# A change to a kernel

A Trainium2 kernel in raw Bass. Each change is traced through the code before it is run; then its result is given, and at the end why.

## The inputs

From the reference program:

~~~python
D_MODEL = 1024
BATCH = 1
SEQ = 256
DEPTH = 1
SSD_INNER = 2 * D_MODEL
SSD_HEAD_DIM = 64
SSD_HEADS = SSD_INNER // SSD_HEAD_DIM
SSD_GROUPS = 8
SSD_HEADS_PER_GROUP = SSD_HEADS // SSD_GROUPS
SSD_STATE = 128
SSD_CONV = 4
SSD_CHUNK = 128
SSD_CONV_DIM = SSD_INNER + 2 * SSD_GROUPS * SSD_STATE
SC_WIDTH = D_MODEL
SC_KERNEL = 3
N_EXPERTS = 64
TOP_K = 8
N_EXPERT_GROUPS = 8
TOPK_EXPERT_GROUPS = 4
D_EXPERT = 256
ROUTED_SCALE = 2.5
MOE_BLOCK = 128
LN_EPS = 1e-5
RMS_EPS = 1e-5
ALPHA = (2.0 * DEPTH) ** 0.25
BETA = (8.0 * DEPTH) ** -0.25
_IN_SIZES = (SSD_INNER, SSD_CONV_DIM, SSD_HEADS, SC_WIDTH, SC_WIDTH, SC_WIDTH, D_MODEL, D_MODEL)
IN_COLS = int(sum(_IN_SIZES))
IN_SPLITS = [int(v) for v in np.cumsum(_IN_SIZES)[:-1]]
DEPTH_2 = 2
HEAD_DIM = 64
FOX_HEADS = 8
FOX_WIDTH = FOX_HEADS * HEAD_DIM
POOL_GROUPS = 4
POOL_WINDOWS = (2, 4, 8, 16)
POOL_WIDTH = D_MODEL - FOX_WIDTH
POOL_GROUP_DIM = POOL_WIDTH // POOL_GROUPS
Q_BLOCK = 128
DECAY_LORA = 64
def setup_inputs(seed=0):
    out = dict(first_inputs(seed))
    for name, value in second_inputs(seed + 1).items():
        if name != "x":
            out[name + "_2"] = value
    return out
def setup_inputs(seed=0):
    import zlib
    import numpy as np
    out = dict(_drawn_inputs(seed))
    spreads = {}
    factors = {'ssd_conv_b': 8.0,
     'ssd_D': 7.569,
     'ssd_norm_w': 2.861,
     'hy_q_gain_2': 4.024,
     'hy_k_gain_2': 4.089,
     'rw_k_k_2': 6.462,
     'rw_ln_b_2': 6.932}
    for name, (base, spread) in spreads.items():
        noise = np.random.default_rng([zlib.crc32(name.encode()), seed]).standard_normal(out[name].shape)
        drawn = base * np.exp(spread * noise) if base else spread * noise
        out[name] = __import__('jax').numpy.asarray(drawn.astype(out[name].dtype))
    for name, factor in factors.items():
        out[name] = (out[name] * factor).astype(out[name].dtype)
    return out
~~~

## The kernel

This version passes the check below. Parts that the changes do not touch are left out, as marked.

~~~python
from contextlib import ExitStack
import numpy as np
import concourse.bass as bass
from concourse import mybir
from concourse.alu_op_type import AluOpType as ALU
ACT = mybir.ActivationFunctionType
F32 = mybir.dt.float32
F32R = mybir.dt.float32r
BF16 = mybir.dt.bfloat16
I32 = mybir.dt.int32
AX = mybir.AxisListType.X
P = 128
T = 256
D = 1024
ALPHA = 2.0 ** 0.25
TILE = 128
SLOT = 16 * TILE
RING = 7
NARROW = 4
RING_KB = 10
HI_KB = RING_KB + 8 * RING
HIS = 3
AREA = HI_KB + 8 * HIS
N_EXPERTS = 64
FIXED = 6
MORE = (68, 76, 84, 92, 8, 48)
# ... lines 27 to 31 left out
        self.flag, self.limit, self.after, self.items, self.adds = flag, limit, after, [], 0
class Queue:
# ... lines 34 to 37 left out
        self.flags = None
    def into(self):
        return self.open[-1].items if self.open else self.items
    def do(self, after, emit):
        count = self.side if self.open else self.main
        for b in self.open:
            b.adds += 1
        count.count += 1
        self.into().append((tuple(flat(after)), emit, count, 1))
        return (count, count.count)
# ... lines 48 to 52 left out
        self.flags = (tuple(flat(after)), row)
        self.items.append(("flags",))
    def branch(self, flag, limit, after=()):
# ... lines 56 to 86 left out
    def act(self, after, out, in_, func=ACT.Copy, **kw):
        return self.do(after, lambda e: e.activation(out, in_, func, **kw))
    def tt(self, after, out, a, b, op):
        return self.do(after, lambda e: e.tensor_tensor(out, a, b, op=op))
    def ts(self, after, out, a, s1, op0, s2=None, op1=ALU.bypass, **kw):
        return self.do(after, lambda e: e.tensor_scalar(out, a, s1, s2, op0=op0, op1=op1, **kw))
    def stt(self, after, out, a, s, b, op0, op1):
        return self.do(after, lambda e: e.scalar_tensor_tensor(out, a, s, b, op0=op0, op1=op1))
    def copy(self, after, out, a):
        return self.do(after, lambda e: e.tensor_copy(out, a))
# ... lines 97 to 100 left out
    def mm(self, after, *calls):
        def emit(e):
            for out, lhsT, rhs, start, stop in calls:
                ins = e.matmul(out, lhsT, rhs, start=start, stop=stop, skip_group_check=True)
            return ins
        return self.do(after, emit)
# ... lines 107 to 121 left out
        self.t, self.free = t, []
# ... lines 123 to 126 left out
        self.index, self.key, self.tiles, self.split = index, key, tiles, split
        self.done = []
class Core:
# ... lines 130 to 150 left out
        return self.nc.alloc_sbuf_tensor_at(name, list(shape), dt, offset=self.base + int(kb * 1024))
    def load(self, out, in_, after=(), queue=None):
# ... lines 153 to 157 left out
        self.sp.append((list(flat(after)), lambda e: e.dma_start(out, in_).then_inc(load.sem, 16)))
# ... lines 159 to 184 left out
class Stream:
    def __init__(self, core, plan, wts, experts):
        self.core, self.experts = core, experts
# ... lines 188 to 192 left out
        at = [RING_KB + 8 * i for i in range(RING)] + [AREA + k for k in MORE] + [HI_KB + 8 * i for i in range(HIS)]
        self.raw = [core.buf(f"wraw{i}", kb, [P, SLOT]) for i, kb in enumerate(at)]
        self.lo = [core.buf(f"wlo{i}", kb, [P, SLOT], F32R) for i, kb in enumerate(at[:RING])]
        self.hi = [core.buf(f"whi{i}", HI_KB + 8 * i, [P, SLOT], F32R) for i in range(HIS)]
        self.before = [()] * len(at)
        sems = [Count(f"ring{i}", core.sem(f"ring{i}")) for i in range(len(at))]
        user = [None] * len(at)
        hi_user = [None] * HIS
        at = turn = wide = nsplit = 0
# ... lines 202 to 243 left out
        _, place, part, group = s.key
# ... lines 245 to 260 left out
    def split(self, s, engine=None):
        core, last = self.core, s.hi_prev
        engine = engine or self.lo_engines[s.index % len(self.lo_engines)]
        s.lo = self.lo[s.place]
        a = core.act.act([s.landed, last.done if last else []], s.hi[:, 0:s.n], s.raw[:, 0:s.n])
        b = engine.tt([a], s.lo[:, 0:s.n], s.raw[:, 0:s.n], s.hi[:, 0:s.n].bitcast(F32), ALU.subtract)
        s.ready = [a, b]
    def take(self, key):
        s = self.slots[self.next]
        assert s.key == key, (s.key, key)
        self.next += 1
        self.issue(s.index + len(self.raw))
        self.look(s, self.lead - self.late)
        return s
# ... lines 275 to 280 left out
    def ahead(self, upto, engine=None, now=None):
# ... lines 282 to 291 left out
GROUPS_OF = {"f": [], "s": [], "p": [], "q": []}
for kind, size, number in (("f", 2, FIXED // 2), ("s", 1, SOLO), ("p", 2, (N_EXPERTS - FIXED - SOLO - 4 * QUAD) // 2), ("q", 4, QUAD)):
    first = sum(len(g) for gs in GROUPS_OF.values() for g in gs)
    GROUPS_OF[kind] = [tuple(range(p, p + size)) for p in range(first, first + size * number, size)]
FLAGS = [g for gs in GROUPS_OF.values() for g in gs]
KINDS = {kind: iter(gs) for kind, gs in GROUPS_OF.items()}
GROUPS = [next(KINDS[k]) for k in "fffqsqsqsqpqsqssqsqsppppppq"]
ROUNDS = {1: 2, 2: 4, 4: 3}
PARAMS = []
def param(name, n):
    at = sum(k for _, k in PARAMS)
# ... lines 303 to 305 left out
C_CONVW = param("ssd_conv_w", 128)
# ... lines 307 to 310 left out
C_LN1G = param("ln1_g", 8)
# ... lines 312 to 328 left out
C_KA = param("rw_k_a", 8)
C_RK = param("rw_r_k", 8)
NPAR = sum(k for _, k in PARAMS)
def plan():
    out = []
    def add(key, tiles, split=True):
        out.append((key, tiles, split))
    def pair(key, mat, m0, nk=8, split=True):
# ... lines 337 to 352 left out
    for what, mat, m0 in (("sc_b", "w_in", 6176), ("sc_out", "w_sc_out", 0), ("gb", "w_in", 10272)):
# ... lines 354 to 377 left out
        for half in range(2):
# ... lines 379 to 382 left out
    def across(key, mat, m0, split=True):
        for half in range(2):
            add((key, half), [(mat, P * k, m0 + P * m) for k in range(4 * half, 4 * half + 4) for m in range(4)], split)
    def ffn(n):
        for m in range(22):
            add(("gate_up", n, m), [(f"{w}{n}", P * k, P * m) for k in range(8) for w in ("ffn_gate", "ffn_up")])
        tiles = [(f"ffn_down{n}", P * k, P * m) for m in range(8) for k in range(22)]
# ... lines 390 to 401 left out
    for i, k0 in enumerate((4, 6, 0, 2)):
# ... lines 403 to 455 left out
def layer(S, keys, x, evac, banks, nk=8, steps=2, half=None):
    K = S.core
    hi, lo, ready = x
    mts = {}
    mine = {}
    for key in keys:
        tiles = list(enumerate(S.find(key).tiles))
        n = len(tiles) // 2
        mine[key] = tiles if half is None else tiles[n * half:n * (half + 1)]
        for _, (mat, _, m0) in mine[key]:
            mts.setdefault((mat, m0), len(mts))
    for key in keys:
        s = S.find(key) if half else S.take(key)
        nt = len(mine[key])
        for n, (t, (mat, k0, m0)) in enumerate(mine[key]):
            mt, k = mts[mat, m0], k0 // P
            pairno, odd = divmod(mt, 2)
            first, last = k == 0 and odd == 0, k == nk - 1
# ... lines 474 to 494 left out
    for _ in main:
        for _ in range(per):
# ... lines 497 to 502 left out
    for _ in gen:
        for _ in range(n - 1):
# ... lines 505 to 511 left out
        for _ in gen:
            pass
def halves(ap):
    return ap.rearrange("p (i t) -> p i t", i=2)
def split_x(K, xh, xl, k, x32, after, eng=None):
# ... lines 517 to 521 left out
        self.K, self.bank, self.eps = K, bank, eps
# ... lines 523 to 527 left out
        self.done = self.K.pe.mm([ready, b.free if first else []], *[
            (b[:, i:i + 1], tile[:, P * i:P * (i + 1)], self.K.c["mean"][:, 0:1], first and i == 0, last) for i in range(2)])
# ... lines 530 to 534 left out
        K, b = self.K, self.bank
        t = K.act.act([self.done, self.early], self.cols, b[:, 0:2], ACT.Sqrt, bias=K.par[:, C_EPS + self.eps:C_EPS + self.eps + 1])
        b.free = [t]
        return K.dve.recip([t], self.cols, self.cols)
    def row(self, t):
        K, b = self.K, self.bank
        t = K.pe.mm([t, b.free], *[(b[:, P * i:P * (i + 1)], self.cols[:, i:i + 1].to_broadcast([P, P]), K.c["ident"][:, :], i == 0, True) for i in range(2)])
        return b[:, 0:T], t
def layer_norm(K, src, ready, sq, bm, bv, sq_free, out, dst=None, mean=None, gain=None):
    dst = dst or src
    made = []
# ... lines 546 to 557 left out
        bm.free = [made]
    if gain:
        _, gmean, bg, tile, spare = gain
        a = K.dve.ts([t, gmean[1]], spare, bm[:, 0:T], gmean[0], ALU.mult)
        a = K.dve.stt([a, tg], tile, bg[:, 0:T], 1.0 / D, spare, ALU.mult, ALU.subtract)
        bm.free, bg.free = [made, a], [a]
# ... lines 564 to 573 left out
    bv.free = [late[7][1]]
# ... lines 575 to 577 left out
def modulation(K, S, i, share=False):
# ... lines 579 to 595 left out
        K.prod_free = [t]
# ... lines 597 to 600 left out
        K.mod_ready[j] = K.dve.stt([t, K.t_par], K.mod[:, j:j + 1], K.acc[:, j:j + 1], plus, K.par[:, C_BADA + j:C_BADA + j + 1], ALU.add, ALU.add)
def first_block(K, S):
    pe, act, dve, pool = K.pe, K.act, K.dve, K.pool
    B = K.banks
# ... lines 605 to 612 left out
    K.csil = csil = K.buf("csil", A + 64, [P, D])
# ... lines 614 to 624 left out
    K.scr = K.buf("scr", A + 115, [P, D], BF16)
# ... lines 626 to 629 left out
    K.prod = K.buf("prod", A + 96, [P, D])
    K.prod_free, K.prod_also = [], []
    t_x = K.load(xf[:, :, :], K.ins["xT"].rearrange("p (j t) -> p j t", t=T))
    setup(K)
    par, t_par, ident = K.par, K.t_par, K.c["ident"]
    K.t_csil = K.load(csil[:, :], K.ins["c"].to_broadcast([P, D]))
    S.issue(1)
    t_mask = K.load(mask[:, :], K.cst("mask"), queue=act)
    K.t_csil = act.act([K.t_csil], csil[:, :], csil[:, :], ACT.Silu)
# ... lines 639 to 641 left out
    made = [dve.tt([t], xf[:, j, :], xf[:, j, :], B[0][:, 0:T], ALU.subtract) for j in range(8)]
    mods = [modulation(K, S, j, True) for j in range(8)]
    S.lead = 1
# ... lines 645 to 655 left out
    for j in range(8):
# ... lines 657 to 667 left out
        tiles = [(B[m // 2][:, T * (m % 2):T * (m % 2 + 1)], slice(TILE * m, TILE * (m + 1))) for m in range(16)]
        for m, (o, w) in enumerate(tiles):
            first = j == 0 and m % 2 == 0
            pe.mm([s.ready[0], h_ready[j], made if m == 0 else t_r if m == 14 else []],
                  (o, s.hi[:, w], h_hi[:, j, :], first, False), (o, s.hi[:, w], h_lo[:, j, :], False, False))
        done = [pe.mm([s.ready], (o, s.lo[:, w], h_hi[:, j, :], False, j == 7)) for o, w in tiles]
# ... lines 674 to 676 left out
        B[i].free = [act.act([done[2 * i + 1], K.prod_free], ch[:, 2 * i:2 * i + 2, :], halves(B[i][:, :]))]
# ... lines 678 to 680 left out
        b.free = [dve.tt([done[9 + 2 * i], B[i].free], o, halves(b[:, :]), o, ALU.mult)]
# ... lines 682 to 688 left out
    def steps_dt():
# ... lines 690 to 707 left out
        t1 = dve.ts([t, ta], dA[:, :], d, K.small[0:32, 0:1], ALU.mult, -1.0, ALU.mult)
        t2 = dve.fill([t], z2, 0.0)
# ... lines 710 to 713 left out
        tt = pe.tr([t3, K.t_cst, b.free], ident,
                   *[(b[:, 32 * i:32 * (i + 1)], d[:, P * i:P * (i + 1)]) for i in range(2)],
                   *[(b[:, 64 + 32 * i:96 + 32 * i], Acs[:, P * i:P * (i + 1)]) for i in range(2)])
        t4 = dve.copy([tt], dtT[:, :, :], b[:, 0:64].rearrange("p (i h) -> p i h", i=2))
        t5 = dve.copy([tt], AcsT[:, :, :], b[:, 64:128].rearrange("p (i h) -> p i h", i=2))
        b.free = [t4, t5]
# ... lines 720 to 725 left out
        for made, o, t in late:
            made.append(act.act([t], o, o, ACT.Silu))
        late.clear()
    def conv(dst, tile0, made):
        def evac(pairno, bank, done):
            t, js = [], (2 * pairno, 2 * pairno + 1)
            src = [bank[:, T * i:T * (i + 1)] for i in range(2)]
            for i, j in enumerate(js):
                f = tile0 + j
                t.append(act.act([done, t_par], dst[:, j, :], src[i], ACT.Identity, bias=par[:, C_CONVB + f:C_CONVB + f + 1],
                                 scale=par[:, C_CONVW + 96 + f:C_CONVW + 97 + f]))
# ... lines 737 to 752 left out
    def ssd():
# ... lines 754 to 772 left out
        def decay(n):
# ... lines 774 to 777 left out
            for j in range(2):
                te.append(act.act([tr, E_free.get(n - 2)], E[:, r, j, 0:T], bank[:, T * j:T * (j + 1)], ACT.Relu, scale=-1.0,
                                  bias=AcsT[:, 0, h0 + j:h0 + j + 1]))
                te.append(act.act([tr, E_free.get(n - 2)], E[:, r, j, T:384], bank[:, T * j + P:T * (j + 1)], ACT.Relu,
                                  scale=-1.0, bias=AcsT[:, 1, h0 + j:h0 + j + 1]))
# ... lines 783 to 847 left out
        for _ in range(later):
# ... lines 849 to 870 left out
    def evac_gb(i):
        def evac(_, bank, done):
            q = i % 2
            t = act.act([done, gate_free[q]], gate[:, q, :, :], halves(bank[:, :]), ACT.Tanh, scale=0.5)
            t2 = pool.ts([t], gate[:, q, :, :], gate[:, q, :, :], 0.5, ALU.mult, 0.5, ALU.add)
            o = yb[:, 2 * i:2 * i + 2, :]
            t2 = pool.tt([t2, yb_made[2 * i]], o, o, gate[:, q, :, :], ALU.mult)
# ... lines 878 to 881 left out
    def evac_ga(i):
        def evac(_, bank, done):
            o = ga[:, 2 * i:2 * i + 2, :]
            t = act.act([done, yb_made], o, halves(bank[:, :]), ACT.Tanh, scale=0.5)
            t2 = pool.ts([t], o, o, 0.5, ALU.mult, 0.5, ALU.add)
# ... lines 887 to 897 left out
    K.prod, K.prod_also = K.buf("prod2", A + 44, [P, D]), y_made
# ... lines 899 to 904 left out
    def evac_z(g):
        def evac(_, bank, done):
            q, y = g % 2, xs[:, 2 * g:2 * g + 2, :]
            t = act.act([done, tz_free[q]], tz[:, q, :, :], halves(bank[:, :]), ACT.Silu)
            t2 = dve.tt([t, y_made], y, y, tz[:, q, :, :], ALU.mult)
            tz_free[q] = [t2]
            g_made.append(t2)
            sq_made[g] = act.act([t2, sq_free[q]], sqz[:, q, :, :], y, ACT.Square)
# ... lines 913 to 921 left out
    def roots(n):
        o, b = r8[:, 4 * n:4 * n + 4, :], ms[n]
        t = act.act([st["ms"], y_made], o, b[:, 0:8].rearrange("p (g i) -> p g i", i=2), ACT.Sqrt, scale=4.0, bias=par[:, C_EPS:C_EPS + 1])
        b.free = [t]
# ... lines 926 to 928 left out
    def norm_y(groups):
        def lo(f, i, a):
            yn_free[i] = [a, dve.tt([a], y_lo[:, f, :], yn[:, i, :], y_hi[:, f, :].bitcast(F32), ALU.subtract)]
            y_ready.append(yn_free[i])
        late = None
        for g in groups:
# ... lines 935 to 939 left out
            for i in range(2):
                f = 2 * g + i
                t = dve.stt([t_b, g_made[g], yn_free[i]], yn[:, i, :], xs[:, f, :], par[:, C_NORM + f:C_NORM + f + 1],
                            b[:, T * (g % 2):T * (g % 2 + 1)], ALU.mult, ALU.mult)
                made.append(t)
                if late:
                    lo(*late)
# ... lines 947 to 949 left out
        lo(*late)
# ... lines 951 to 983 left out
    x1 = K.buf("x1", A + 40, [P, 8, T])
# ... lines 985 to 989 left out
    t_xa = act.act([t_xa], xa[:, :, :], xa[:, :, :], ACT.Copy, scale=ALPHA)
    v_ready = []
    def evac_o(pairno, bank, done):
        for i in range(2):
            j = 2 * pairno + i
            v_ready.append(dve.stt([done, t_xa, K.mod_ready[16 + j]], v[:, j, :], bank[:, T * i:T * (i + 1)],
                                   K.mod[:, 16 + j:17 + j], xa[:, j, :], ALU.mult, ALU.add))
        return v_ready[-2:]
    gains, scale = par[:, C_LN1G:C_LN1G + 8], K.mod[:, 32:40]
# ... lines 999 to 1003 left out
    ln_mean, ln_two = K.small[:, 16:18], K.small[:, 18:20]
    ln = dict(w_sq=w_sq, w_v=w_v, bs=bs, mean=ln_mean, two=ln_two)
    def prepare_mean():
        b = B[6]
        t = pe.mm([b.free], (b[:, 0:16], K.c["mean"][:, :], par[:, C_LN1G:C_LN1G + 16], True, True))
        b.free = st["ln"] = [dve.do([t], lambda e: e.tensor_reduce(ln_mean, b[:, 0:16].rearrange("p (n j) -> p n j", n=2), AX, ALU.add))]
        t = dve.ts([st["ln"]], b0[:, :], par[:, C_LN1B:C_LN1B + 8], ln_mean[:, 1:2], ALU.subtract)
        t1 = dve.tt([t], two8[:, 0, :], b0[:, :], b0[:, :], ALU.mult)
        t2 = dve.tt([t], two8[:, 1, :], b0[:, :], gains, ALU.mult)
        st["ln"] = [t1, t2, dve.fill([], w_sq[:, :, 0], 1.0 / D), dve.stt([], w_sq[:, :, 1], gains, 1.0 / D, gains, ALU.mult, ALU.mult),
                    dve.fill([], w_v[:, :, 0], 1.0 / D), dve.ts([], w_v[:, :, 1], gains, 1.0 / D, ALU.mult),
                    dve.ts([t2], w_v[:, :, 2], two8[:, 1, :], 1.0 / D, ALU.mult), dve.tt([t, K.mod_ready[32:40]], bs[:, :], b0[:, :], scale, ALU.mult)]
    def prepare_two():
        b = B[7]
        t = pe.mm([st["ln"], b.free], (b[:, 0:16], K.c["mean"][:, :], two8[:, :, :].rearrange("p n j -> p (n j)"), True, True))
        t = dve.do([t], lambda e: e.tensor_reduce(ln_two, b[:, 0:16].rearrange("p (n j) -> p n j", n=2), AX, ALU.add))
        b.free = [t]
# ... lines 1021 to 1033 left out
        S.before[i] = m_ready
    S.late = 0
    return v, t_m, t_v, ln
def moe(K, S, v, t_m, t_v, ln, norm):
    pe, act, dve = K.pe, K.act, K.dve
    B, A, R = K.banks, AREA, AREA + 56
    par, ident = K.par, K.c["ident"]
# ... lines 1041 to 1045 left out
    x1 = K.buf("x1", A + 40, [P, 8, T])
# ... lines 1047 to 1049 left out
    hs_hi = K.buf("hs_hi", A + 65, [P, 2, T], F32R)
    hs_lo = K.buf("hs_lo", A + 115, [P, 2, T], F32R)
# ... lines 1052 to 1055 left out
    balpha = K.buf("ln_balpha", A + 67, [P, 8])
# ... lines 1057 to 1063 left out
    for j in range(8):
        t_d.append(dve.tt([t_m], v[:, j, :], v[:, j, :], bm[:, 0:T], ALU.subtract))
        if j == 0:
            a = dve.copy([t_v], vc[:, :, 0:3], bv[:, 0:6].rearrange("p (i n) -> p i n", i=2))
            bv.free = [a]
        if j in (1, 2):
            o = vc[:, :, j]
            a = dve.stt([a], o, mean, (ln["mean"][:, 0:1], ln["two"][:, 1:2])[j - 1], o, ALU.mult, ALU.subtract)
            if j == 1:
                t_nm = a
    bm.free = [t_d]
# ... lines 1075 to 1083 left out
    def some_e(n):
        for j in range(len(e_made), n):
            e_made.append(dve.stt([t_nm, t_d[j]], h2[:, j, :], v[:, j, :], par[:, C_LN1G + j:C_LN1G + j + 1], bn[:, 0:T], ALU.mult, ALU.add))
    t_alpha = dve.ts([], balpha[:, :], par[:, C_LN1B:C_LN1B + 8], ALPHA, ALU.mult)
    some_e(4)
    a = dve.copy([t_sq], sc[:, :, 0:2], bs[:, 0:4].rearrange("p (i n) -> p i n", i=2))
    bs.free = [a]
    t_r = act.act([a], r, var, ACT.Sqrt, bias=par[:, C_EPS:C_EPS + 1])
    t = dve.tt([t_gb], w, nm, nm, ALU.mult)
    a = dve.tt([a, t], gg, gg, w, ALU.subtract)
# ... lines 1094 to 1096 left out
    a = dve.stt([a], gg, ngb, -2.0, gg, ALU.mult, ALU.add)
    a = dve.tt([a], gg, gg, r, ALU.mult)
    a = act.act([a], r1, gg, ACT.Sqrt, bias=ln["two"][:, 0:1])
    early = act.act([t_r], K.small[:, 20:21], ln["two"][:, 0:1], ACT.Sigmoid)
    some_e(8)
    bn.free = e_made
# ... lines 1103 to 1108 left out
    for j in range(8):
        t = act.act([t_r1, t_sq], q[:, j, :], b1[:, 0:T], ACT.Identity, scale=ln["bs"][:, j:j + 1], bias=K.mod[:, 24 + j:25 + j])
        a = dve.stt([t_rr], h2[:, j, :], h2[:, j, :], K.mod[:, 32 + j:33 + j], brr[:, 0:T], ALU.mult, ALU.mult)
        h2_ready.append(dve.tt([a, t], h2[:, j, :], h2[:, j, :], q[:, j, :], ALU.add))
    b1.free, brr.free = [t], [a]
    for j in range(8):
        t_hi.append(act.act([h2_ready[j]], h2_hi[:, j, :], h2[:, j, :]))
    s = S.take("router")
# ... lines 1117 to 1133 left out
    M = K.buf("M", R + 4, [P, 2, 64], BF16)
# ... lines 1135 to 1137 left out
    G = K.buf("G", R + 5, [P, 2, 64])
    Gs = K.buf("Gs", R + 5.5, [P, 2, 2, 64], F32R)
    rm = K.buf("rm", R + 6.5, [P, 2, 64])
    rmT = K.buf("rmT", R + 7, [64, T], BF16)
    flags = K.buf("flags", R + 7.5, [1, len(GROUPS)], I32)
# ... lines 1143 to 1148 left out
    Pi = K.buf("Pi", R + 2.5, [64, 64])
    Pib = K.buf("Pib", R + 2.75, [64, 64], BF16)
    rmTu = K.buf("rmTu", R + 3, [64, T], BF16)
    kc = K.buf("kc", R + 3.75, [64, 2])
    cb = K.buf("cb", R + 3.875, [64, 2], BF16)
    GT = K.buf("GT", R, [64, T])
    t_sig = act.act([t], sig[:, :, :], halves(b[:, 0:P]), ACT.Sigmoid)
    b.free = [t_sig]
    t = dve.copy([K.t_late], tri[:, :], K.c["tri"])
    t_bf = [t, dve.fill([], ones[:, :], 1.0), dve.copy([K.t_cst], one_of[:, :], ident[0:64, 0:64])]
    def split_h2(n):
        for j in range(len(h2_split), n):
            h2_split.append([t_hi[j], dve.tt([t_hi[j]], h2_lo[:, j, :], h2[:, j, :], h2_hi[:, j, :].bitcast(F32), ALU.subtract)])
    bias = K.c["router_bias"]
    split_h2(4)
    t = dve.tt([t_sig, K.t_late], bi[:, :, :], sig[:, :, :], bias.unsqueeze(1).to_broadcast([P, 2, 64]), ALU.add)
    t = [dve.do([t], lambda e, i=i, g=g: e.max(out=g8[:, 8 * i + g, :], in_=bi[:, i, 8 * g:8 * g + 8]))
# ... lines 1166 to 1168 left out
    both = [slice(8 * i, 8 * i + 8) for i in range(2)]
    other = [gs[:, a].unsqueeze(1).to_broadcast([P, 8, 8]) for a in both]
    one = [gs[:, a].unsqueeze(2).to_broadcast([P, 8, 8]) for a in both]
    t1 = [dve.tt([t], eq[:, a, :], other[i], one[i], ALU.is_equal) for i, a in enumerate(both)]
    t2 = [dve.tt([t], gt[:, a, :], other[i], one[i], ALU.is_gt) for i, a in enumerate(both)]
    before = K.c["before"].rearrange("p (g h) -> p g h", g=8)
    t1 = [dve.tt([t1[i]], eq[:, a, :], eq[:, a, :], before, ALU.mult) for i, a in enumerate(both)]
    t = [dve.tt([t1[i], t2[i]], gt[:, a, :], gt[:, a, :], eq[:, a, :], ALU.add) for i, a in enumerate(both)]
    t = dve.do([t], lambda e: e.tensor_reduce(cnt[:, :], gt[:, :, :], AX, ALU.add))
    t = dve.ts([t], cnt[:, :], cnt[:, :], 4.0, ALU.is_ge, -1e30, ALU.mult)
    t = [dve.tt([t], bm[:, i, :].rearrange("p (g h) -> p g h", g=8), bi[:, i, :].rearrange("p (g h) -> p g h", g=8),
                cnt[:, a].unsqueeze(2).to_broadcast([P, 8, 8]), ALU.add) for i, a in enumerate(both)]
    t = [dve.do([t[i]], lambda e, i=i: e.max(out=mx[:, i, :], in_=bm[:, i, :])) for i in range(2)]
    t = [dve.do([t[i]], lambda e, i=i: e.match_replace(out=mr[:, i, :], in_to_replace=mx[:, i, :], in_values=bm[:, i, :], imm_value=-2e30))
         for i in range(2)]
    t_M = [dve.tt([t[i]], M[:, i, :], mr[:, i, :], bm[:, i, :], ALU.is_lt) for i in range(2)]
    hs_ready = []
    st = {}
    def evac_gate(_, bank, done):
        st["g"] = act.act([done], hs[:, :, :], halves(bank[:, :]), ACT.Silu)
        return [st["g"]]
    def evac_up(_, bank, done):
        t = dve.tt([done, st["g"]], hs[:, :, :], halves(bank[:, :]), hs[:, :, :], ALU.mult)
        for i in range(2):
            hs_ready.append(split_x(K, hs_hi, hs_lo, i, hs[:, i, :], [t]))
# ... lines 1194 to 1196 left out
    for n, b in enumerate((B[4], B[5], B[6], B[2])):
        i, q = divmod(n, 2)
        t = pe.tr([b.free, h2_ready], ident, *[(b[:, P * f:P * (f + 1)], h2[:, 4 * q + f, P * i:P * (i + 1)]) for f in range(4)])
        o = slice(512 * q, 512 * (q + 1))
        t1 = act.act([t], n_hi[:, i, o], b[:, :])
        t2 = dve.tt([t1], n_lo[:, i, o], b[:, :], n_hi[:, i, o].bitcast(F32), ALU.subtract)
        b.free = [t2]
        n_made.append(t2)
# ... lines 1205 to 1213 left out
    free = {"xg0": [], "xg1": [], "sg": [hs_ready], "hm": [hs_ready]}
    made = {}
    def onehot(g, j, q):
        n = len(g)
        w = P // n
        made["P"] = dve.tt([made["rm"], K.t_late, free.get(f"P{q}")], Pm[:, q, :, :].rearrange("p i (e s) -> p i e s", e=n),
                           made["places"][:, :, g[0]:g[0] + n].unsqueeze(3).to_broadcast([P, 2, n, w]),
                           iota[:, w * j:w * (j + 1)].unsqueeze(1).unsqueeze(1).to_broadcast([P, 2, n, w]), ALU.is_equal)
    def gather(q):
        out = []
        for half in range(2):
# ... lines 1225 to 1229 left out
            out.append(act.act([t], o, src) if half == 0 else dve.copy([t], o, src))
            b.free = [out[-1]]
        made[f"xg{q}"] = out
    def places(g, j, q, z):
        n = len(g)
        w = P // n
        b = B[7]
        t = pe.mm([b.free, t_rm, made["P"], t_G, t_bf],
                  *[(b[w * e:w * (e + 1), 0:T], one_of[:, g[e]:g[e] + 1].to_broadcast([64, w]), rmT[:, :], True, True) for e in range(n)],
                  *[(b[:, T:T + 2 * n], Pm[:, q, i, :], Gs[:, i, :, g[0]:g[0] + n], False, i == 1) for i in range(2)])
        free[f"P{q}"] = [t]
        a = dve.ts([t, K.t_late, free.get(f"PT{z}")], PT[z], b[:, 0:T], K.c[f"slot{n}"][:, j:j + 1], ALU.is_equal)
        c = dve.do([t, free.get(f"gc{q}"), free.get("junk")],
                   lambda e: e.tensor_tensor_reduce(junk[:, 0:2 * n], b[:, T:T + 2 * n], K.c[f"of{n}"], 1.0, 0.0, ALU.mult, ALU.add,
                                                    gc[:, q:q + 1]))
        free["junk"] = [c]
        b.free = [a, c]
        made[f"PT{z}"], made[f"gc{q}"] = a, c
    def up(b, q, ws):
        n = len(ws) // 2
        w = P // n
        for half in range(2):
            calls = []
            for k in range(4 * half, 4 * half + 4):
                for e in range(n):
                    calls.append((b[w * e:w * (e + 1), :], xg[:, q, k, w * e:w * (e + 1)],
                                  ws[n * half + e].raw[:, 512 * (k % 4):512 * (k % 4 + 1)], k == 0, k == 7))
            mine = ws[n * half:n * (half + 1)]
            t = pe.mm([b.free if half == 0 else [], made[f"xg{q}"], [s.ready for s in mine]], *calls)
            for s in mine:
                s.done.append(t)
        free[f"xg{q}"] = [t]
        made["up"] = t
    def middle(b, q):
        t = act.act([made["up"], free.get("sg")], sg[:, :], b[:, 0:T], ACT.Silu)
        t = dve.stt([t, made[f"gc{q}"], free.get("hm")], hm[:, :], sg[:, :], gc[:, q:q + 1], b[:, T:2 * T], ALU.mult, ALU.mult)
        b.free = free["sg"] = free[f"gc{q}"] = [t]
        made["hm"] = t
    def turn(b):
        t = pe.tr([b.free, made["hm"]], ident, *[(b[:, P * k:P * (k + 1)], hm[:, P * k:P * (k + 1)]) for k in range(2)])
        free["hm"] = [t]
        t = act.act([t, free.get("hmT")], hmT[:, :, :], b[:, 0:T].rearrange("p (k s) -> p k s", k=2))
        b.free = [t]
        made["hmT"] = t
    def down(q, ws):
        out, w = [], P // len(ws)
        for n in range(2):
            b, o = B[5 + n], slice(512 * n, 512 * (n + 1))
            t = pe.mm([b.free, made["hmT"], [s.ready for s in ws]],
                      *[(b[w * e:w * (e + 1), :], hmT[:, k, w * e:w * (e + 1)], s.raw[:, D * k + 512 * n:D * k + 512 * (n + 1)],
                         k == 0, k == 1) for k in range(2) for e, s in enumerate(ws)])
            a = act.act([t, free[f"y{q}"]], y_hi[:, q, o], b[:, :])
            a = dve.tt([a], y_lo[:, q, o], b[:, :], y_hi[:, q, o].bitcast(F32), ALU.subtract)
            b.free = [a]
            out.append(a)
        for s in ws:
            s.done.append(t)
        free["hmT"] = [t]
        made[f"y{q}"] = out
    def combine(q, z):
        calls = []
        for m in range(8):
            o = acc[m // 2][:, T * (m % 2):T * (m % 2 + 1)]
            for y in (y_hi, y_lo):
                calls.append((o, y[:, q, P * m:P * (m + 1)], PT[z], False, False))
# ... lines 1295 to 1301 stand in the diff
                *[(bc[0:64, P + 64:P + 65], M[:, i, :], ones[:, 0:1], False, i == 1) for i in range(2)])
    own = K.c["own"]
    t_rm = dve.tt([t_c], rmU[:, :, :], halves(bc[:, 0:P]), M[:, :, :], ALU.mult)
    made["rm"], made["places"] = t_rm, rmU
    onehot(GROUPS[0], 0, 0)
    t1 = dve.tt([t_c], kb[:, :], bc[0:64, P:P + 64], K.c["bump"][0:64, :], ALU.add)
    t2 = dve.tt([t_c], kc[:, 0:1], bc[0:64, P + 64:P + 65], own[0:64, 0:1], ALU.add)
    t3 = dve.copy([t_c], cb[:, 0:1], bc[0:64, P + 64:P + 65])
    t4 = dve.copy([K.t_late], cb[:, 1:2], own[0:64, 1:2])
    bc.free = [t1, t2, t3, t_rm]
    t = dve.tt([t_M], G[:, :, :], sig[:, :, :], M[:, :, :], ALU.mult)
    t1 = dve.stt([t1, t2], tie[:, :], kb[:, :], kc[:, 0:1], K.c["upto"][0:64, :], ALU.is_equal, ALU.mult)
    t = dve.do([t], lambda e: e.tensor_reduce(gsum[:, :], G[:, :, :], AX, ALU.add))
    t1 = dve.stt([t1], kb[:, :], kb[:, :], kc[:, 0:1], tie[:, :], ALU.is_gt, ALU.add)
    t = dve.recip([t], gsum[:, :], gsum[:, :])
    t1 = dve.do([t1], lambda e: e.tensor_reduce(kc[:, 1:2], kb[:, :], AX, ALU.add))
    t_G = [dve.ts([t], G[:, i, :], G[:, i, :], gsum[:, i:i + 1], ALU.mult, 2.5, ALU.mult) for i in range(2)]
    t_Pi = dve.ts([t1, K.t_late], Pi[:, :], iota[0:64, 0:64], kc[:, 1:2], ALU.is_equal)
    t_Pib = dve.copy([t_Pi], Pib[:, :], Pi[:, :])
    drain(layer(S, ["sh_up"], (h2_hi, h2_lo, h2_split), evac_up, [B[1]]))
    S.before[RING + 4] = S.before[RING + 5] = [hs_ready]
    s_down = S.take("sh_down")
    free["y0"] = free["y1"] = [n_made, h2_split]
    gather(0)
    t_row = row(bq, t_r, r)
    t = pe.tr([bg.free, t_G], ident, *[(bg[0:64, P * i:P * (i + 1)], G[:, i, :]) for i in range(2)])
    t_G = bg.free = [dve.copy([t], GT[:, :], bg[0:64, 0:T])]
    t = pe.tr([bu.free, t_rm], ident, *[(bu[0:64, P * i:P * (i + 1)], rmU[:, i, :]) for i in range(2)])
    t_rmT = bu.free = [dve.copy([t], rmTu[:, :], bu[0:64, 0:T])]
    t = pe.mm([bc.free, t_Pib, t3, t4], (bc[0:1, 0:64], cb[:, 1:2], Pib[:, :], True, True), (bc[0:1, 64:P], cb[:, 0:1], Pib[:, :], False, True))
    t1 = dve.copy([t], order[:, :], bc[0:1, 0:64])
# ... lines 1333 to 1351 stand in the diff
        at = [f.stop, o.stop]
        t_flags.append(dve.do([t2], lambda e, f=f, n=len(kind[0]), o=o: e.tensor_reduce(
            flags[:, o], K.small[0:1, f].rearrange("p (g e) -> p g e", e=n), AX, ALU.max)))
    t_x1 = []
    for j in range(8):
        a = dve.stt([t_row], x1[:, j, :], v[:, j, :], par[:, C_LN1G + j:C_LN1G + j + 1], bq[:, 0:T], ALU.mult, ALU.mult)
# ... lines 1358 to 1373 stand in the diff
        q, r = i % 2, 1 - i % 2
        then = GROUPS[i + 1] if i + 1 < len(GROUPS) else None
        if i:
            wu = [S.take(("expert", p, half, g)) for half in range(2) for p in g]
            up(B[4], q, wu)
        if then:
            onehot(then, 0, r)
# ... lines 1381 to 1388 stand in the diff
            places(then, 0, r, r)
        wd = [S.take(("expert", p, 2, g)) for p in g]
        down(q, wd)
        flag = FLAGS.index(g)
        before = dict(free), [list(flat(b.free)) for b in B]
        for j in range(1, ROUNDS[len(g)]):
            for queue in (pe, act, dve):
                queue.branch(flag, P // len(g) * j, made["acc"] if j > 1 else [])
            onehot(g, j, q)
            gather(q)
            places(g, j, q, 2)
            up(B[7], q, wu)
            middle(B[7], q)
            turn(B[5])
            down(r, wd)
            combine(r, 2)
        for j in range(1, ROUNDS[len(g)]):
            for queue in (pe, act, dve):
                queue.close()
        for k, tokens in before[0].items():
            free[k] = list(dict.fromkeys(flat([free[k], tokens])))
        for b, tokens in zip(B, before[1]):
            b.free = list(dict.fromkeys(flat([b.free, tokens])))
    combine(q, q)
    v3 = K.buf("v3", A + 16, [P, 8, T])
    sq3 = K.buf("sq3", A + 32, [P, 8, T])
    x2 = K.buf("x2", A + 40, [P, 8, T])
    v_ready, x2_ready = [], []
    for j in range(8):
        v_ready.append(dve.stt([made["acc"], t_x1, K.mod_ready[40 + j]], v3[:, j, :], acc[j // 2][:, T * (j % 2):T * (j % 2 + 1)],
                               K.mod[:, 40 + j:41 + j], x1[:, j, :], ALU.mult, ALU.add))
        acc[j // 2].free = [v_ready[-1]]
    def out_x2(j, t):
        x2_ready.append(act.act([t], x2[:, j, :], v3[:, j, :], ACT.Identity, bias=par[:, C_LN2B + j:C_LN2B + j + 1],
                                scale=par[:, C_LN2G + j:C_LN2G + j + 1]))
        if j % 2:
            norm.pair(j // 2, x2, x2_ready[j - 1:], after)
    after = [made["acc"]] + [s.done for s in S.user[RING:]]
    S.ahead(S.next + HIS, K.pool)
    layer_norm(K, v3, v_ready, sq3, B[4], B[5], [made["acc"]], out_x2)
    return x2, x2_ready, after, norm
def layer_across(S, keys, x, evac, banks):
    K = S.core
    hi, lo, ready = x
    mine = [banks[(K.turn + i) % len(banks)] for i in range(2)]
    K.turn += 2
    for n, key in enumerate(keys):
        s = S.take(key)
        for q in range(4):
            k = 4 * n + q
            w = slice(512 * q, 512 * (q + 1))
            first, last = k == 0, k == 4 * len(keys) - 1
            for i in range(2):
                b, t = mine[i], slice(P * i, P * (i + 1))
                after = [s.ready, ready[k], b.free if first else []]
                if s.split:
                    tok = K.pe.mm(after, (b[:, :], hi[:, k, t], s.hi[:, w], first, False), (b[:, :], lo[:, k, t], s.hi[:, w], False, False),
                                  (b[:, :], hi[:, k, t], s.lo[:, w], False, last))
                else:
                    tok = K.pe.mm(after, (b[:, :], hi[:, k, t], s.raw[:, w], first, last))
# ... lines 1449 to 1453 left out
class Rms:
    def __init__(self, K, total, sq, r=None, gain=None, hi=None, lo=None):
        self.K, self.total, self.sq, self.r, self.gain, self.hi, self.lo = K, total, sq, r, gain, hi, lo
        self.ready = [None] * 8
        self.done = []
    def pair(self, n, x, ready, after=(), eng=None):
        K = self.K
        for j in (2 * n, 2 * n + 1):
            if self.hi is None:
                break
            c = K.par[:, self.gain + j:self.gain + j + 1]
            a = K.act.act([ready, after], self.hi[:, j, :], x[:, j, :], ACT.Copy, scale=c)
            b = K.dve.stt([a], self.lo[:, j, :], x[:, j, :], c, self.hi[:, j, :].bitcast(F32), ALU.mult, ALU.subtract)
# ... lines 1467 to 1472 left out
        self.done = [t] if eng is K.pool else [self.done, t]
    def sums(self):
        o = self.total[:, 0, :]
        self.done = [self.K.pool.tt(self.done, o, o, self.total[:, 1, :], ALU.add)]
    def finish(self, bank, parts):
        root = InverseRoot(self.K, bank, 1)
        for n, p in enumerate(parts):
# ... lines 1480 to 1485 left out
        bank.free = [t]
        return t, cols
def log1p_exp(dve, act, u, p, z, z2, t):
# ... lines 1489 to 1495 left out
    for c in (15, 13, 11, 9, 7, 5, 3):
        t = dve.stt([t], p, p, 2.0 / c, z2, ALU.add, ALU.mult)
    t = dve.stt([t], p, p, 2.0, z, ALU.add, ALU.mult)
# ... lines 1499 to 1504 left out
def fox(K, S, x2, x2_ready, after, norm, out):
    pe, act, dve, pool = K.pe, K.act, K.dve, K.pool
    B, A = K.banks, AREA
    par, ident = K.par, K.c["ident"]
# ... lines 1509 to 1519 left out
    small = K.buf("f_small", A + 69.25, [P, 8, 6])
    lg = K.buf("lg", A + 70, [P, 2, 2, 384])
    at = K.buf("at", A + 76, [P, 2, T])
# ... lines 1523 to 1534 left out
    h = (norm.hi, norm.lo, norm.ready)
# ... lines 1536 to 1549 left out
    def evac_f(_, bank, done):
        t = dve.tt([done, st["r"]], f[:, 0, :], bank[0:8, 0:T], r[0:8, :], ALU.mult)
        st["f"] = act.act([t], f[:, 0, :], f[:, 0, :], ACT.Identity, bias=par[0:8, C_FB:C_FB + 1])
        return [t]
    def steps_c():
        x, w, p, z, z2 = (f[:, i, :] for i in range(5))
        t = dve.stt([st["f"]], w, x, -1.0, x, ALU.mult, ALU.min)
        for t in log1p_exp(dve, act, w, p, z, z2, t):
            yield
        t = dve.stt([t], w, x, 0.0, p, ALU.min, ALU.subtract)
        t = dve.do([t, dve.fill([], z2, 0.0)], lambda e: e.tensor_tensor_scan(c[:, :], w, z2, 0.0, ALU.add, ALU.add))
        t2 = dve.ts([t], nc[:, :], c[:, :], -1.0, ALU.mult)
        for _ in range(4):
            yield
        b = B[7]
        tt = pe.tr([t, b.free], ident, *[(b[:, 8 * i:8 * (i + 1)], c[:, P * i:P * (i + 1)]) for i in range(2)])
        t3 = dve.copy([tt], cT[:, :, :], b[:, 0:16].rearrange("p (i h) -> p i h", i=2))
        b.free = [t3]
        st["c"] = [t2, t3]
# ... lines 1569 to 1571 left out
    def evac_qk(half):
        def evac(pairno, bank, done):
            j = 4 * half + 2 * pairno
            t = dve.tt([done, st["r"]], q[:, j:j + 2, :], halves(bank[:, :]), twice, ALU.mult)
# ... lines 1576 to 1592 left out
    def qk_norm():
# ... lines 1594 to 1597 left out
        t = act.act([t], r16[:, :], b[0:16, 0:T], ACT.Sqrt, bias=par[0:16, C_QKE:C_QKE + 1])
        b.free = [t]
        t_r = dve.recip([t], r16[:, :], r16[:, :])
        yield
        for j in range(4):
# ... lines 1603 to 1607 left out
            for m in range(2):
                n = j + 4 * m
                col = (C_QG, C_KG)[m]
                out.append(dve.stt([t, q_made[n]], q[:, n, :], q[:, n, :], par[:, col:col + 1], b[:, T * m:T * (m + 1)], ALU.mult, ALU.mult))
# ... lines 1612 to 1616 left out
    def attention():
        spans = ((0, P, 0), (P, 384, 1))
        p_made = {}
        def scores(j):
# ... lines 1621 to 1629 left out
            for e in range(2):
                h_, l = 2 * j + e, lg[:, j % 2, e, :]
                m = small[:, h_, :]
                made = []
                for a, z, i in spans:
                    made.append(dve.stt([t, st["c"], t_neg, lg_free.get((j - 2, e))], l[:, a:z], B[3 + e][:, a:z], cT[:, i, h_:h_ + 1],
# ... lines 1636 to 1638 left out
                for a, z, i in spans:
                    t2 = dve.do([made[i]], lambda e_, l=l, a=a, z=z, i=i, m=m: e_.tensor_reduce(m[:, i:i + 1], l[:, a:z], AX, ALU.max, negate=True))
                    sums.append(act.act([t2], l[:, a:z], l[:, a:z], ACT.Exp, bias=m[:, i:i + 1], accum_out=m[:, 2 + i:3 + i]))
                t2 = dve.recip([sums], m[:, 4:6], m[:, 2:4])
                p_made[j, e] = [dve.ts([t2], l[:, a:z], l[:, a:z], m[:, 4 + i:5 + i], ALU.mult) for a, z, i in spans]
# ... lines 1644 to 1651 left out
        def values(j):
            b = B[5]
            t = pe.mm([p_made[j, 0], p_made[j, 1], v_made, b.free],
                      *[(b[64 * e:64 * (e + 1), P * i:T], v[:, i, P * j + 64 * e:P * j + 64 * (e + 1)], pT[:, e, T * i:(T, 384)[i]], i == 0, i == 1)
                        for i in range(2) for e in range(2)])
            pT_free[:] = [t]
            m = j % 2
            t = dve.tt([t, og_made[j], at_free[m]], at[:, m, :], b[:, 0:T], og[:, j, :], ALU.mult)
            b.free = [t]
            cat_ready[j] = at_free[m] = split_x(K, cat_hi, cat_lo, j, at[:, m, :], [t])
# ... lines 1662 to 1665 left out
        for j in range(4):
            turn(j)
            yield
            values(j)
# ... lines 1670 to 1672 left out
    def evac_v(i, bank, done):
        v_made[i] = act.act([done, st["rT"]], v[:, i, :], bank[:, :], ACT.Copy, scale=st["cols"][:, i:i + 1])
        return [v_made[i]]
    u_made = [None] * 2
    def evac_u(i, bank, done):
        u_made[i] = act.act([done, st["rT"]], u[:, i, :], bank[:, :], ACT.Copy, scale=st["cols"][:, i:i + 1])
        return [u_made[i]]
    def evac_og(pairno, bank, done):
        o = og[:, 2 * pairno:2 * pairno + 2, :]
        t = dve.tt([done, st["r"]], o, halves(bank[:, :]), twice, ALU.mult)
        a = act.act([t], o, o, ACT.Tanh, scale=0.5)
# ... lines 1684 to 1700 left out
    def mixed():
        s = S.take("pool")
        for g in range(4):
            b = dense[K.turn % 3]
            K.turn += 1
            wh, wl = s.hi[:, P * g:P * (g + 1)], s.lo[:, P * g:P * (g + 1)]
            t = pe.mm([s.ready, pl_ready[g], b.free], (b[:, 0:T], wh, pl_hi[:, g, :], True, False), (b[:, 0:T], wh, pl_lo[:, g, :], False, False),
                      (b[:, 0:T], wl, pl_hi[:, g, :], False, True))
            if g == 3:
                s.done.append(t)
            t = act.act([t], pl[:, g, :], b[:, 0:T], ACT.Copy, scale=par[:, C_PSC + g:C_PSC + g + 1])
# ... lines 1712 to 1716 left out
    def project(n):
        s = S.take(("hy_out", n))
        for t, (_, k0, m0) in enumerate(s.tiles):
            k, m = k0 // P, m0 // P
            b = four[m // 2]
            o = b[:, T * (m % 2):T * (m % 2 + 1)]
            wh, wl = s.hi[:, P * t:P * (t + 1)], s.lo[:, P * t:P * (t + 1)]
            first, last = n == 0 and t % 2 == 0 and m % 2 == 0, n == 3 and t % 2 == 1
            tok = pe.mm([s.ready if t == 0 else [], b.free if first else [], cat_ready[k]],
                        (o, wh, cat_hi[:, k, :], first, False), (o, wh, cat_lo[:, k, :], False, False), (o, wl, cat_hi[:, k, :], False, last))
            if last and m % 2:
                i = slice(m - 1, m + 1)
                e = dve.tt([tok], x2[:, i, :], halves(b[:, :]), x2[:, i, :], ALU.add)
# ... lines 1730 to 1736 left out
    S.lo_engines = (pool,)
# ... lines 1738 to 1742 left out
    for n, _ in enumerate(fill):
# ... lines 1744 to 1747 left out
    S.lo_engines = (dve,)
# ... lines 1749 to 1754 left out
def ffn(K, S, n, x, x_ready, norm, out, after=()):
    pe, act, dve, pool = K.pe, K.act, K.dve, K.pool
    B, A = K.banks, AREA
# ... lines 1758 to 1762 left out
    h = (norm.hi, norm.lo, norm.ready)
    twice = norm.r.unsqueeze(1).to_broadcast([P, 2, T])
    m_ready = []
    free, sg_free = [[], []], [[], []]
# ... lines 1767 to 1781 left out
    def evac(m, bank, done):
        rest()
        t = dve.tt([done, st["r"], sg_free[m % 2], after], sg[:, m % 2, :, :], halves(bank[:, :]), twice, ALU.mult)
# ... lines 1785 to 1809 left out
    ready = [None] * 8
# ... lines 1811 to 1815 left out
def rwkv(K, S, x, x_ready, norm, out):
    pe, act, dve, pool = K.pe, K.act, K.dve, K.pool
    B, A, Q = K.banks, AREA, RING_KB + 8 * NARROW
    par, ident = K.par, K.c["ident"]
# ... lines 1820 to 1852 left out
    (rr, t_r), _ = norm.finish(B[7], [norm.total[:, 0, :], norm.total[:, 1, :], norm.sq[:, 0, :], norm.sq[:, 1, :]])
# ... lines 1854 to 1863 left out
    def mix(c, after=()):
# ... lines 1865 to 1869 left out
    def halve(c, after=()):
        pairs = [slice(2 * n, 2 * n + 2) for n in range(4)]
        made = [act.act([mixed[c][pair], after], mix_hi[c][:, pair, :], mixes[c][:, pair, :]) for pair in pairs]
# ... lines 1873 to 1878 left out
    first = mix("w")
# ... lines 1880 to 1884 left out
    B[7].free = [h_made]
    drain(mix("a"), mix("k"))
    st = {}
    S.lead = 1
# ... lines 1889 to 1943 left out
        ss.free = t = act.act([t], o, ss[:, 0:8].rearrange("p (i h) -> p i h", i=2), ACT.Sqrt)
# ... lines 1945 to 1947 left out
    def prepare(n):
# ... lines 1949 to 1954 left out
        for i in range(2):
            o, c = slice(T * i, T * (i + 1)), j + i
            tka.append(act.act([a_made[c], t_omka, t_low1, tmp_free[q]], quads(tk[:, o]), both(bk, c, 1, 1), ACT.Identity,
                               scale=par[:, C_KA + c:C_KA + c + 1], bias=cols[:, c:c + 1]))
# ... lines 1959 to 1970 left out
        b.free = kk
# ... lines 1972 to 1981 left out
        for i, _ in enumerate(part):
# ... lines 1983 to 2011 left out
        for i, n, bank, done in held:
# ... lines 2013 to 2079 left out
        for half in range(2):
# ... lines 2081 to 2089 left out
        b.free = [st["bonus"]]
    def beside(main, *sides):
        for i, _ in enumerate(main):
# ... lines 2093 to 2131 left out
    def scale(c):
# ... lines 2133 to 2137 left out
    up = lambda q: upper[1 - q]
# ... lines 2139 to 2172 left out
    def gate():
        s = S.take("g2")
        for i in range(2):
# ... lines 2176 to 2186 left out
            t1 = pool.tt([t_ln, bv_made[i]], bv[:, i, :], bv[:, i, :], lnb[:, :], ALU.add)
# ... lines 2188 to 2222 left out
    def outs(i, half):
# ... lines 2224 to 2228 left out
        hi, lo = (o[:, 4 * half:4 * half + 4, P * i:P * (i + 1)] for o in (o_hi, o_lo))
# ... lines 2230 to 2238 left out
    def values(c):
        for half in range(2):
            b = ry(c, half)
            st["av", c, half] = pe.mm([G_made[c], V_made[c], b.free], *[
                (b[r_, 64 * (n % 8):64 * (n % 8) + 64], Gm[c][vr(c), n, r_], UV[vr(c), c, 64 * n:64 * n + 64], n % 8 == 0, c == 0)
                for n in hs(half) for r_ in [slice(0, P) if n % 8 == 0 else ur(c)]])
            yield
# ... lines 2246 to 2268 left out
    first = chained(values(0), products(1, st["rk"], dve))
# ... lines 2270 to 2381 left out
def pack(i):
# ... lines 2383 to 2415 left out
    at = 0
# ... lines 2417 to 2423 left out
    for e in range(N_EXPERTS):
        up = np.concatenate([i["w_gate"][0][e], i["w_up"][0][e]], axis=1)
# ... lines 2426 to 2464 left out
def setup(K):
# ... lines 2466 to 2468 left out
    at = 0
# ... lines 2470 to 2477 left out
    at = NPAR
# ... lines 2479 to 2494 left out
def program(nc, ins, out):
    with ExitStack() as ctx:
# ... lines 2497 to 2499 left out
        first, mix, second = ffn_norm(K, 0), rwkv_norm(K), ffn_norm(K, 1)
# ... lines 2501 to 2521 left out
~~~

## The check

Each version is built for the chip and then run in the instruction-level simulator with its race detector on. The run must end, and the outputs must be finite and agree with the reference within bounds. A version can fail by a data race, a semaphore race, a deadlock, NaN or inf, wrong values, a read of memory that it has not written, or a refusal by the build. The simulator fills memory that was never written with NaN and refuses most reads of bytes that still belong to an earlier tile. The race detector takes semaphore waits and drains, with what follows from them, as order. Queue order serves between TensorE's matmuls and transposes, except in the row-tile case below; on another engine it does not order a compute instruction's write after an earlier compute instruction's read, whatever the distance. It also counts as data races, when nothing orders them, two engines on one PSUM bank and 32-partition quadrant, reads included; two matmuls from different row tiles of one tiling mode into one bank and quadrant; and two Pool instructions in which different Q7 cores both read or both write the same 16 partitions, the cores being counted from each operand's start partition. A wait on an engine's compute instruction covers its earlier compute instructions. Most reads of SBUF or PSUM bytes last written under another tensor's name are refused, padding included.

## Change 1, to the kernel above

~~~diff
--- before.py
+++ after.py
@@ -1295,7 +1295,7 @@
         t = pe.mm([made[f"y{q}"], made[f"PT{z}"]], *calls)
         free[f"y{q}"] = free[f"PT{z}"] = [t]
         made["acc"] = t
-    bc, bq, bg, bu = B[7], B[3], B[2], B[0]
+    bc, bq, bg, bu = B[7], B[4], B[2], B[0]
     t_c = pe.mm([bc.free, t_bf, t_M], (bc[:, 0:64], tri[:, :], M[:, 0, :], True, True),
                 (bc[:, 64:P], ones[:, :], M[:, 0, :], False, False), (bc[:, 64:P], tri[:, :], M[:, 1, :], False, True),
                 *[(bc[0:64, P:P + 64], ones[:, 0:64], M[:, i, :], False, i == 1) for i in range(2)],
@@ -1333,19 +1333,31 @@
     S.order, S.order_ready = order, [t1]
     t2 = dve.copy([t], K.small[0:1, 0:64], bc[0:1, 64:P])
     bc.free = [t1, t2]
+    def shared_down(n0):
+        for n, (_, k0, m0) in list(enumerate(s_down.tiles))[n0:n0 + 8]:
+            m, k = m0 // P, k0 // P
+            o = B[m // 2][:, T * (m % 2):T * (m % 2 + 1)]
+            wh, wl = s_down.hi[:, P * n:P * (n + 1)], s_down.lo[:, P * n:P * (n + 1)]
+            first = k == 0 and m % 2 == 0
+            t = pe.mm([s_down.ready, hs_ready[k], B[m // 2].free if first else []],
+                      (o, wh, hs_hi[:, k, :], first, False), (o, wh, hs_lo[:, k, :], False, False),
+                      (o, wl, hs_hi[:, k, :], False, False))
+        s_down.done = [t]
+    shared_down(0)
+    t = pe.mm([bc.free, t_Pib, t_rmT, t_G, t_Pi],
+              *[(bc[:, 64 * i:64 * (i + 1)], rmTu[:, P * i:P * (i + 1)], Pib[:, :], i == 0, True) for i in range(2)],
+              *[(bc[:, 384 + 64 * i:448 + 64 * i], GT[:, P * i:P * (i + 1)], Pi[:, :], False, True) for i in range(2)],
+              (bc[0:64, P:P + T], Pib[:, :], rmTu[:, :], False, True))
+    shared_down(8)
+    t1 = dve.copy([t], rmT[:, :], bc[0:64, P:P + T])
+    a = dve.copy([t], Gs[:, :, 0, :], halves(bc[:, 384:512]))
+    t_G = dve.tt([a], Gs[:, :, 1, :], halves(bc[:, 384:512]), Gs[:, :, 0, :].bitcast(F32), ALU.subtract)
+    a = dve.copy([t], rm[:, :, :], halves(bc[:, 0:P]))
+    bc.free = t_rm = [a, t1, t_G]
+    made["rm"], made["places"] = t_rm, rm
+    places(GROUPS[0], 0, 0, 0)
     wu = [S.take(("expert", p, half, GROUPS[0])) for half in range(2) for p in GROUPS[0]]
     up(B[4], 0, wu)
-    t = pe.mm([t_G, t_Pi], *[(bg[:, 64 * i:64 * (i + 1)], GT[:, P * i:P * (i + 1)], Pi[:, :], i == 0, True) for i in range(2)])
-    t = dve.copy([t], Gs[:, :, 0, :], halves(bg[:, 0:P]))
-    t_G = dve.tt([t], Gs[:, :, 1, :], halves(bg[:, 0:P]), Gs[:, :, 0, :].bitcast(F32), ALU.subtract)
-    bg.free = [t_G]
-    t = pe.mm([bc.free, t_Pib, t_rmT], *[(bc[:, 64 * i:64 * (i + 1)], rmTu[:, P * i:P * (i + 1)], Pib[:, :], i == 0, True) for i in range(2)],
-              (bc[0:64, P:P + T], Pib[:, :], rmTu[:, :], False, True))
-    a = dve.copy([t], rm[:, :, :], halves(bc[:, 0:P]))
-    t1 = dve.copy([t], rmT[:, :], bc[0:64, P:P + T])
-    bc.free = t_rm = [a, t1]
-    made["rm"], made["places"] = t_rm, rm
-    places(GROUPS[0], 0, 0, 0)
     t_flags, at = [], [0, 0]
     for kind in GROUPS_OF.values():
         f, o = slice(at[0], at[0] + len(kind) * len(kind[0])), slice(at[1], at[1] + len(kind))
@@ -1358,16 +1370,6 @@
         t_x1.append(act.act([a, t_alpha], x1[:, j, :], x1[:, j, :], ACT.Identity, bias=balpha[:, j:j + 1], scale=ALPHA))
     bq.free = [a]
     free["y0"] = free["y1"] = [free["y0"], t_x1]
-    def shared_down():
-        for n, (_, k0, m0) in enumerate(s_down.tiles):
-            m, k = m0 // P, k0 // P
-            o = B[m // 2][:, T * (m % 2):T * (m % 2 + 1)]
-            wh, wl = s_down.hi[:, P * n:P * (n + 1)], s_down.lo[:, P * n:P * (n + 1)]
-            first = k == 0 and m % 2 == 0
-            t = pe.mm([s_down.ready, hs_ready[k], B[m // 2].free if first else []],
-                      (o, wh, hs_hi[:, k, :], first, False), (o, wh, hs_lo[:, k, :], False, False),
-                      (o, wl, hs_hi[:, k, :], False, False))
-        s_down.done.append(t)
     for q in (pe, act, dve):
         q.load_flags(t_flags, flags[:, :])
     for i, g in enumerate(GROUPS):
@@ -1381,8 +1383,6 @@
         middle(B[4], q)
         if i:
             combine(r, r)
-        else:
-            shared_down()
         turn(B[7])
         if then:
             gather(r)
~~~

### Trace

1. The hunks, in order.
 - Hunk 1: `bq` moves from `B[3]` to `B[4]`. `bc`, `bg`, `bu` stay on B[7], B[2], B[0].
 - Hunk 2a: `shared_down(n0)` is defined here, eight tiles per call, writing B[0] to B[3] from `s_down`; `s_down.done = [t]` replaces the append.
 - Hunk 2b: the G permutation matmuls move from `bg` to `bc[:, 384:512]`, joined with the rm and rmT matmuls into one `pe.mm`; the copies to `rmT`, `Gs` and `rm` follow.
 - Hunk 2c: `places(GROUPS[0], 0, 0, 0)` now precedes the take of `wu` and `up(B[4], 0, wu)`.
 - Hunk 3: the old `shared_down` definition, after the x1 loop, goes.
 - Hunk 4: the call at `i == 0` between `middle` and `turn` goes.

2. Hunk 1: who writes and reads `bq`? The writer is `t_row = row(bq, t_r, r)`, issued after `gather(0)`. The body of this `row` is left out, but its result is read as `bq[:, 0:T]` by `a = dve.stt([t_row], x1[:, j, :], v[:, j, :], ..., bq[:, 0:T], ALU.mult, ALU.mult)` for j = 0 to 7. Then comes `bq.free = [a]`. So columns 0 to 255 of B[4], all 128 partitions, must hold the broadcast until the eighth stt. Question: does anything write B[4] in that interval?

3. Who else touches B[4]? The new text places `up(B[4], 0, wu)` after `places(...)` and before `t_flags, at = [], [0, 0]`; the x1 loop stands after the flags loop. So on the PE queue the order is row into B[4], transposes, order matmuls, shared_down, permutation, places, then up into B[4].
 `GROUPS[0]` is the first "f" group, (0, 1), so n = 2 and w = 64. The first call is half 0, k = 0, e = 0: `b[0:64, :]`, start True. The next is e = 1: `b[64:128, :]`, start True. The middle trip, half 1, k = 4, accumulates onto the same rows. The last, k = 7, e = 1, ends them. Every trip covers all 512 columns, so columns 0 to 255 of all four quadrants are overwritten.

4. Does up wait for the x1 reads? Its tokens are `b.free if half == 0`, `made["xg0"]` and `s.ready` of the weight slots. When up is emitted, the x1 instructions have not been emitted, so no token of theirs can be in `B[4].free`; `bq.free = [a]` is executed in Python only after the loop. Whatever the unseen `row` stores in `free` can name only earlier instructions. `made["xg0"]` was made by `gather(0)`, before `row`. The slots' ready tokens come from weight loads that have no dependence on x1 stated in the printed lines. So up is not ordered after the x1 reads.

5. Could the x1 reads be ordered before or after up in some other way? Their only printed wait is `[t_row]`, a PE token earlier than up; a wait on a PE instruction covers earlier ones, never a later one. The DVE instructions before x1 in its queue include those of `places`, which wait on the places matmul. That matmul also precedes up. The flag reductions wait on `t2`, a DVE token. The first DVE instruction tied to up is the stt of `middle`, behind `t = act.act([made["up"], ...])`, and it is issued after x1. Nothing pushes x1 behind up either, and that direction would leave x1 with expert products in place of the row. The PSUM page of the Trainium skill says TensorE writing and VectorE reading one bank and quadrant at once is `PSUM_COLLISION`. Here the two accesses are unordered and cover the same bytes, so the detector has a read against a write with no path between them.

6. Was the interval closed before the change? With `bq = B[3]`, up on B[4] missed it, and shared_down into B[3], m = 6, came after the x1 loop and waited on `B[m // 2].free`, holding `[a]`. The new bank is what exposes the reads.

7. Hunk 2a: shared_down against `bu` and `bg`. The first matmul of each bank waits `B[m // 2].free`: B[0] has `t_rmT`, the copy out of `bu`; B[2] has `t_G`, the copy out of `bg`. Both frees are set above the call. B[1] and B[3] hold what layer and earlier unseen lines left; those lines are left out. The tile order of `sh_down` is left out too, so the split into two calls of eight is not checked beyond covering indices 0 to 15. The local `t` in the function does not disturb the outer `t`. `s_down.done` ends as the second call's last token, which covers the first call on PE.

8. Hunk 2b: bank layout of B[7]. rm uses columns 0 to 127, the rmT block 128 to 383 on partitions 0 to 63, G 384 to 511; 512 columns in all, disjoint. The first matmul has start True over 128 partitions, so it clears the bank's bits in all quadrants. The second, i = 1, is False and finds its bits clear, so it overwrites; G and rmT likewise. Waits: `bc.free` is `[t1, t2]`, the reads of the order and count rows; `t_rmT`, `t_G` (the GT copy), `t_Pi` and `t_Pib` cover the operands. Operand dtypes are the ones the removed lines used, in SBUF.

9. The copies out. `rmT`, `Gs` half 0 and `rm` wait `[t]`; the Gs remainder waits `[a]` and reads both the bank and Gs half 0. `bc.free = t_rm = [a, t1, t_G]` holds every reader. `places` waits `b.free`, `t_rm` and `t_G`, so its overwrite of B[7] follows all of them and its operands are written. This part closes.

10. Hunks 3 and 4: the removed call at i = 0 carried acc initialisation. The accumulating `combine` matmuls, all start False, come later in PE order than both new calls, and shared_down's starts clear each bank at its even m, k = 0. The banks 0 to 3 are not named by `up`, `middle`, `turn` or `down`, which use B[4] to B[7]; gather's banks are left out. Deadlock: shared_down waits on slots and `hs_ready`, none of which depends on the later experts in the printed lines.

11. Weighing. The moved matmuls and the permutation hold on the printed lines. The fault is B[4]: `up(B[4], 0, wu)` overwrites the broadcast row that the later eight x1 reads take from `bq[:, 0:T]`, with neither side waiting on the other. The missing order is there on every schedule, so the race should be reported first; wrong x1 values are possible if the write wins. The forecast is a data race on PSUM bank 4 between TensorE and VectorE.

Verdict before the run: it fails with a data race (chance of passing: 4 in 100).

### Result

The version failed with a data race.

~~~text
PsumBankConflict: PSUM bank conflict (core 0): DVE READ(ps4) and the earlier PE WRITE(ps4) both use PSUM bank 4, partitions 0-31, and nothing orders them: the earlier instruction is PE instruction #3409 and engine DVE is only synchronized with PE instructions through #3400.
Prior Instruction I-5702 :  PE Matmult wait:S[ring10]>=16 out=[dt.float32@ps4_set:[[512, 64], [1, 512]]] in=[dt.float32@wraw9_58_set:[[2048, 128], [1, 512]], dt.float32@xg_180_set+512:[[2048, 128], [1, 64]]] start_tensor_calc=False stop_tensor_calc=False tile_size=(128, 64) tile_position=(0, 0) 
Current Instruction I-23546 : DVE TensorScalarPtr out=[dt.float32@x1_133_set:[[2048, 128], [1, 256]]] in=[dt.float32@v_117_set:[[2048, 128], [1, 256]], dt.float32@par_100_set+264:[[1351, 128], [1, 1]], dt.float32@ps4_set:[[512, 128], [1, 256]]] op0=AluOpType.mult reverse0=False op1=AluOpType.mult reverse1=False apply_transpose=False is_tensor_scalar_addr=False is_scalar_tensor_tensor=True is_tensor_tensor_scan=False negate_second_output=False  update:S[s_dve]++1
~~~

## Trying a fix

Steps 3 to 5 found it: PE #3409 is the half 1, k = 4, e = 0 matmul of `up(B[4], 0, wu)`, the DVE reader is an x1 `stt`, ordered only through PE #3400. `up` must follow `bq.free = [a]`, so its existing wait on `B[4].free` counts those reads.

~~~diff
--- before.py
+++ after.py
@@ -1357,6 +1357,4 @@
     made["rm"], made["places"] = t_rm, rm
     places(GROUPS[0], 0, 0, 0)
-    wu = [S.take(("expert", p, half, GROUPS[0])) for half in range(2) for p in GROUPS[0]]
-    up(B[4], 0, wu)
     t_flags, at = [], [0, 0]
     for kind in GROUPS_OF.values():
@@ -1370,4 +1368,6 @@
         t_x1.append(act.act([a, t_alpha], x1[:, j, :], x1[:, j, :], ACT.Identity, bias=balpha[:, j:j + 1], scale=ALPHA))
     bq.free = [a]
+    wu = [S.take(("expert", p, half, GROUPS[0])) for half in range(2) for p in GROUPS[0]]
+    up(B[4], 0, wu)
     free["y0"] = free["y1"] = [free["y0"], t_x1]
     for q in (pe, act, dve):
~~~

`up` now waits on the eighth x1 `stt`, which covers the seven before it. The PE order stays the same: both `shared_down` calls, the permutation, `places`, then `up`. The x1 reads need only the earlier row, so no cycle shows. The takes keep their order. The risk left is a second fault that the race hid, likely in left-out lines about the slots or the frees of B[1] and B[3]. Chance of passing: 87 in 100.

The patched version passed the check.

The run confirms that `up` after `bq.free = [a]` closes the race and that no further fault shows in this check; the patched version was not run on a chip. The patch cures the fault. It gives up the overlap of the first `up` with the x1 reads, and in DVE order `up` also follows the flag reductions. Moving the x1 loop together with `bq.free = [a]` above `wu = [...]` would also order the pair. The try lists the PE order loosely: the permutation stands between `shared_down(0)` and `shared_down(8)`, and it is this order that stays the same.

## Why change 1 failed

The deciding rule, from the message and the PSUM page of the Trainium skill, is that TensorE and VectorE must not use one bank and quadrant unordered. Before the change, `bq = B[3]` kept the row off the bank that `up` writes. A chip's result could be harmed: for accesses that overlap the page measures `PSUM_COLLISION` and wrong reads, and a late read would take expert products (not run).

The trace in hindsight. Step 3 with step 4 decided it, and the message bears out step 5. Recounted: w = 64, column ranges 0 to 127, 128 to 383 and 384 to 511, and sixteen tiles in two calls all hold. Step 3 gives the PE order wrongly where it puts `shared_down` as a whole before the permutation: `shared_down(8)` follows it. Both still precede `places` and `up`, so the finding stands. Step 9 is loose where it says that `bc.free` holds every reader: `a` is reassigned, so the token of the copy into Gs half 0 is not in the list, and is covered through `t_G`, which waits on it. Step 7 leaned on left-out lines for the tile order and the frees of B[1] and B[3], and step 10 for gather's banks; the patched version keeps both `shared_down` calls and the joined permutation and passes, which settles those doubts for the check.

To carry over. When a PSUM value is moved to another bank, check that the next use of that bank by another engine is ordered after every access to the value. Where that order comes from the bank's `free`, as here, the reads must be emitted, and covered by a token in `free`, before that next use is emitted; a token of the last read covers earlier reads on the same engine.
